# A change to a kernel

A Trainium2 kernel in Tile. Each change is traced through the code before it is run; then its result is given, and at the end why.

## The inputs

From the reference program:

~~~python
D_MODEL = 1024
BATCH = 1
SEQ = 1024
DEPTH = 2
BLOCK = 128
A_HEADS = 8
A_HEAD_DIM = 64
A_WIDTH = A_HEADS * A_HEAD_DIM
DILATED = ((128, 1), (512, 4), (2048, 16))
B_WIDTH = D_MODEL - A_WIDTH
SCONV_WIDTH = 3
IN_SPLITS = (A_WIDTH, A_WIDTH, A_WIDTH, B_WIDTH, B_WIDTH, B_WIDTH)
IN_WIDTH = sum(IN_SPLITS)
RET_HEADS = 4
RET_KDIM = D_MODEL // RET_HEADS
RET_VDIM = 2 * D_MODEL // RET_HEADS
RET_CHUNK = 128
ROPE_BASE = 10000.0
D_FF = 2816
FFN_CONV_WIDTH = 3
EPS = 1e-6
N_EVEN = (DEPTH + 1) // 2
N_ODD = DEPTH // 2
kernel_name = "hybrid_dilated_shortconv_retention_trunk"
_drawn_inputs = setup_inputs
def setup_inputs(seed: int = 0) -> dict:
    key = jax.random.key(seed)
    ks = jax.random.split(key, 24)
    nrm = lambda k, shape, s: jax.random.normal(k, shape, jnp.float32) * s
    gain = lambda k, shape: 1.0 + 0.02 * jax.random.normal(k, shape, jnp.float32)
    D = D_MODEL
    return {
        "x": jax.random.normal(ks[0], (BATCH, SEQ, D), jnp.float32),
        "even_norm": gain(ks[1], (N_EVEN, D)),
        "even_w_in": nrm(ks[2], (N_EVEN, D, IN_WIDTH), D ** -0.5),
        "even_q_gain": gain(ks[3], (N_EVEN, A_HEAD_DIM)),
        "even_k_gain": gain(ks[4], (N_EVEN, A_HEAD_DIM)),
        "even_sconv_w": nrm(ks[5], (N_EVEN, SCONV_WIDTH, B_WIDTH), SCONV_WIDTH ** -0.5),
        "even_w_out": nrm(ks[6], (N_EVEN, A_WIDTH + B_WIDTH, D), (A_WIDTH + B_WIDTH) ** -0.5),
        "odd_norm": gain(ks[7], (N_ODD, D)),
        "ret_wq": nrm(ks[8], (N_ODD, D, RET_HEADS * RET_KDIM), D ** -0.5),
        "ret_wk": nrm(ks[9], (N_ODD, D, RET_HEADS * RET_KDIM), D ** -0.5),
        "ret_wv": nrm(ks[10], (N_ODD, D, RET_HEADS * RET_VDIM), D ** -0.5),
        "ret_wg": nrm(ks[11], (N_ODD, D, RET_HEADS * RET_VDIM), D ** -0.5),
        "ret_gn_gain": gain(ks[12], (N_ODD, RET_HEADS, RET_VDIM)),
        "ret_wo": nrm(ks[13], (N_ODD, RET_HEADS * RET_VDIM, D), (RET_HEADS * RET_VDIM) ** -0.5),
        "ffn_norm": gain(ks[14], (DEPTH, D)),
        "ffn_w_up": nrm(ks[15], (DEPTH, D, 2 * D_FF), D ** -0.5),
        "ffn_conv_w": nrm(ks[16], (DEPTH, FFN_CONV_WIDTH, 2 * D_FF), FFN_CONV_WIDTH ** -0.5),
        "ffn_w_down": nrm(ks[17], (DEPTH, D_FF, D), D_FF ** -0.5),
    }
def setup_inputs(seed=0):
    import zlib
    import numpy as np
    out = dict(_drawn_inputs(seed))
    spreads = {}
    factors = {'even_q_gain': 8.0,
     'even_k_gain': 8.0,
     'odd_norm': 3.258,
     'ret_gn_gain': 6.847,
     'ffn_norm': 2.822}
    for name, (base, spread) in spreads.items():
        noise = np.random.default_rng([zlib.crc32(name.encode()), seed]).standard_normal(out[name].shape)
        drawn = base * np.exp(spread * noise) if base else spread * noise
        out[name] = __import__('jax').numpy.asarray(drawn.astype(out[name].dtype))
    for name, factor in factors.items():
        out[name] = (out[name] * factor).astype(out[name].dtype)
    return out
~~~

## The kernel

This version passes the check below. Parts that the changes do not touch are left out, as marked.

~~~python
from itertools import chain
import numpy as np
import concourse.bass as bass
import concourse.tile as tile
from concourse import mybir
F32 = mybir.dt.float32
F32R = mybir.dt.float32r
AF = mybir.ActivationFunctionType
ALU = mybir.AluOpType
P = 128
T = 1024
D = 1024
NT = T // P
KT = D // P
HALF = 512
DFF = 2816
NFF = DFF // P
AH = 8
EPS = 1e-6
RAW = 5
HL = 7
KH = NFF // 2
AHEAD = 2
LOADS = 4
FILL = (1, 2)
PLAN = "s0 g0 q0 s1 q1 r0 t0 s2 q2 c0 g1 r1 s3 q3 t1 c1 g2 h1 r2 t2 h1 c2 g3 r3 h1 t3 h1 c3 h4"
PLAN_LATE = "d1 t0 d1 c0 r1 d1 t1 d1 c1 d2 q2 h1 r2 d1 t2 d1 q3 h1 c2 r3 h1 t3 h1 c3 h4"
PLAN_DOWN = (
    "a0 d2 a1 d2 a2 d2 a3 d2 A0 d3 b0 b1 B0 A1 B1",
    "d1 t0 d1 c0 d4 t1 c1 d3 h1 d2 b2 A2 B2 b3 h1 t2 c2 h2 A3 B3 t3 c3 h4",
)
SFILL = ((1, 1, 2), (1, 0, 2))
OFILL = ((0, 1, 1, 0), (1, 1, 1, 0))
PAIRS = (((0, 2), (1, 3), (4, 6), (5, 7)), ((0, 4), (1, 5), (2, 6), (3, 7)))
ORDER = tuple(t for p in PAIRS[0] for t in p)
PASSES = ((0, 0), (0, 1), (1, 0))
def _constants():
    ident = np.eye(P, dtype=np.float32)
    delta = np.arange(P)[:, None] - (np.arange(T)[None, :] - (T - P))
    count = np.zeros((P, T), np.int64)
    for window, dil in ((128, 1), (512, 4), (2048, 16)):
        count += (delta >= 0) & (delta % dil == 0) & (delta // dil <= window // dil)
    mask = np.where(count > 0, np.log(np.maximum(count, 1)), -1e30).astype(np.float32)
    tri = np.ones((P, HALF), np.float32)
    tri[:, :P] = np.triu(np.ones((P, P), np.float32))
    half = 128
    inv = np.float32(10000.0) ** (-np.arange(half, dtype=np.float32) / np.float32(half))
    ang = (np.arange(T, dtype=np.float32)[:, None] * inv[None, :]).astype(np.float32).astype(np.float64)
    cos, sin = np.cos(ang).T, np.sin(ang).T
    rot = np.zeros((4, 2, P, 4, HALF), np.float32)
    t = np.arange(T, dtype=np.float64)
    for h in range(4):
        lg = np.log1p(-(2.0 ** (-5.0 - h)))
        dq, dk = np.exp(lg * (t - HALF)), np.exp(lg * (HALF - t)) / 16.0
        for i, tab in enumerate((cos * dq, sin * dq, cos * dk, sin * dk)):
            for s in range(2):
                rot[h, s, :, i, :] = tab[:, s * HALF : (s + 1) * HALF]
    return {"c_ident": ident, "c_mask": mask, "c_tri": tri, "c_rot": rot}
def trunk(tc, a):
    nc = tc.nc
    act, dve, pool, pe, sync = nc.scalar, nc.vector, nc.gpsimd, nc.tensor, nc.sync
    PSUM = bass.MemoryType.PSUM
    uid = [0]
    def nm(s):
        uid[0] += 1
        return f"{s}_{uid[0]}"
    class Pool:
        def __init__(self, name, side="left", space=None):
            kw = {} if space is None else {"space": space}
            if space is None:
                kw["reuse_waits"] = "tile"
            self.cm = tc.tile_pool(name=nm(name), bufs=1, side=side, **kw)
            self.p = self.cm.__enter__()
        def tile(self, shape, tag, bufs=1, dt=F32):
            return self.p.tile(shape, dt, tag=tag, name=nm(tag), bufs=bufs)
        def close(self):
            self.cm.__exit__(None, None, None)
    def psum_pool(name):
        return Pool(name, space=PSUM)
    def f(ap):
        return ap.bitcast(F32)
    def split(hi, lo, src, eng=None):
        act.copy(hi, src)
        (eng or pool).tensor_tensor(lo, src, f(hi), ALU.subtract)
    cp = Pool("cp")
    wp = Pool("wp")
    xp = Pool("xp")
    sm = Pool("sm")
    ident = cp.tile([P, P], "ident")
    mhalf = cp.tile([P, 8], "mhalf")
    cols = cp.tile([P, 30], "cols")
    qgain = cp.tile([P, 1], "qgain")
    xb = xp.tile([P, NT, D], "xb")
    def load(src, n=512):
        raw = wp.tile([P, 512], "raw", RAW)
        sync.dma_start(out=raw if n == 512 else raw.rearrange("p (a n) -> p a n", n=n), in_=src)
        return raw
    def hilo(src, into=None, eng=None):
        hl = wp.tile([P, 2, 512], "hl", HL, F32R) if into is None else into
        split(hl[:, 0, :], hl[:, 1, :], src, eng)
        return hl
    def col_block(w, c0, half):
        return load(w[half * 512 : (half + 1) * 512, c0 : c0 + P].rearrange("(a p) n -> p a n", p=P), P)
    def row_block(w, r, c0):
        return load(w[r * P : (r + 1) * P, c0 : c0 + 512])
    def w_cols(w, c0):
        b = [hilo(col_block(w, c0, i)) for i in range(2)]
        return lambda s, k: b[k // 4][:, s, (k % 4) * P : (k % 4 + 1) * P]
    def w_rows(w, r):
        return [hilo(row_block(w, r, hf * 512)) for hf in range(2)]
    def rsqrt_mean(out, ss, n, width):
        pool.tensor_scalar(out, ss, 1.0 / n, EPS, ALU.mult, ALU.add)
        pool.tensor_tensor(out, out, mhalf[:, :width], ALU.pow)
    def row_gains(g, parts):
        for i, t in enumerate(parts):
            sync.dma_start(out=t, in_=g[0:1, i * HALF : (i + 1) * HALF].to_broadcast([P, HALF]))
        return parts
    def inverse_rms(xt, junk):
        ss = sm.tile([P, 1], "ss", 4)
        act.activation(junk, xt, AF.Square, accum_out=ss)
        r = sm.tile([P, 1], "rr", 8)
        rsqrt_mean(r, ss, D, 1)
        return r
    def normed(xt, r, g, xn):
        for i in range(2):
            cs = slice(i * HALF, (i + 1) * HALF)
            dve.scalar_tensor_tensor(xn[:, cs], xt[:, cs], r, g[i], ALU.mult, ALU.mult)
        return xn
    def turn(xn, h, bank):
        pt = bank()
        for k in range(4):
            pe.transpose(pt[:, k * P : (k + 1) * P], xn[:, (4 * h + k) * P : (4 * h + k + 1) * P], ident)
        return pt.rearrange("p (k t) -> p k t", k=4)
    def combine(n, pts, xc, t12, t34):
        ts = slice(n * P, (n + 1) * P)
        b11, b12, b21, b22 = pts
        t1, t2, t3, t4 = (
            t[:, i * HALF : (i + 1) * HALF].rearrange("p (k t) -> p k t", k=4) for t in (t12, t34) for i in range(2)
        )
        def put(b, src, eng):
            split(xc[b][:, 0, :, ts], xc[b][:, 1, :, ts], src, eng)
        act.copy(t4, b12)
        dve.tensor_tensor(t1, t4, b11, ALU.subtract)
        put(0, b11, dve)
        dve.tensor_tensor(t3, b22, t4, ALU.subtract)
        dve.tensor_tensor(t2, b22, t1, ALU.subtract)
        put(2, b22, dve)
        dve.tensor_tensor(t4, t2, b21, ALU.subtract)
        put(1, b21, dve)
        for b, t in ((3, t1), (5, t3), (4, t2), (6, t4)):
            put(b, t, pool)
    def combine_psum(n, pts, xc, t23, b12):
        ts = slice(n * P, (n + 1) * P)
        p11, p12, p21, p22 = pts
        t2, t3, b12 = (t.rearrange("p (k t) -> p k t", k=4) for t in (t23[:, :HALF], t23[:, HALF:], b12[:, :HALF]))
        def put(b, src, eng=dve):
            split(xc[b][:, 0, :, ts], xc[b][:, 1, :, ts], src, eng)
        act.copy(b12, p12)
        put(0, p11)
        dve.tensor_tensor(t3, p22, b12, ALU.subtract)
        put(5, t3, pool)
        dve.tensor_tensor(t2, t3, p11, ALU.add)
        put(4, t2, pool)
        dve.tensor_tensor(p11, b12, p11, ALU.subtract)
        put(2, p22)
        put(1, p21)
        put(3, p11)
        dve.tensor_tensor(p21, t2, p21, ALU.subtract)
        put(6, p21)
    def strassen(w, c1, c2, xc, fp, banks, out, spare=None, lay=0):
        np_ = len(banks)
        width = HALF // np_
        subs = {11: pool, 12: pool, 22: pool} if np_ == 1 else {}
        def product(u, hl, b, first=True):
            for k in range(4):
                for i, (ws, xs) in enumerate(PASSES):
                    pe.matmul(
                        u, hl[:, ws, k * P : (k + 1) * P], xc[b][:, xs, k, cols_],
                        start=(first and k == 0 and i == 0), stop=(k == 3 and i == 2), skip_group_check=True,
                    )
        def half(u, i):
            if lay:
                return u.rearrange("p (b a t) -> p b a t", a=2, b=2)[:, i, ps_ : ps_ + 2 // np_, :]
            return u.rearrange("p (a b t) -> p a b t", a=2, b=2)[:, ps_ : ps_ + 2 // np_, i, :]
        def v(u):
            return u.rearrange("p (a t) -> p a t", t=256)
        def s_tile():
            return fp.tile([P, 512], "s", 3)
        hl = {}
        def weights(name, src, into=None):
            if name not in hl:
                hl[name] = hilo(src, into, subs.get(name, dve))
        for n, bank in enumerate(banks):
            cols_, ps_ = slice(n * width, (n + 1) * width), n
            if n == 0:
                a11 = col_block(w, c1, 0)
                weights(11, a11)
                a21, a22 = col_block(w, c2, 0), col_block(w, c2, 1)
                s1, s2, s3 = s_tile(), s_tile(), s_tile()
                dve.tensor_tensor(s1, a21, a22, ALU.add)
                dve.tensor_tensor(s2, s1, a11, ALU.subtract)
                dve.tensor_tensor(s3, a11, a21, ALU.subtract)
                a12 = col_block(w, c1, 1)
                weights(12, a12)
                if np_ == 2:
                    yield
                u1, u2 = fp.tile([P, T], "u", 4), fp.tile([P, T], "u", 4)
            x, y, wb, z = (bank()[:, :width] for _ in range(4))
            product(x, hl[11], 0)
            act.copy(half(u1, 0), v(x))
            if n == 0:
                weights(22, a22)
            yield
            product(y, hl[12], 1)
            dve.tensor_tensor(half(u1, 0), half(u1, 0), v(y), ALU.add)
            if n == 0:
                weights("s2", s2)
            yield
            product(wb, hl[22], 6)
            if n == 0:
                weights("s1", s1)
                s4 = s_tile()
                dve.tensor_tensor(s4, a12, s2, ALU.subtract)
            yield
            product(x, hl["s2"], 4, False)
            act.copy(half(u1, 1), v(x))
            if n == 0:
# ... lines 228 to 244 left out
    def sweep(lhs, ws, tiles, bank, after=None):
# ... lines 246 to 260 left out
    def run(gen):
        for _ in gen:
            pass
    xtp = Pool("xtp")
    xT = xtp.tile([P, 2, KT, T], "xT", dt=F32R)
    vp = Pool("vp")
    vf = vp.tile([P, NT, HALF], "vf")
    np_ = Pool("nrm", "right")
    w_in = a["even_w_in"][0]
    def load_x(t):
        sync.dma_start(out=xb[:, t, :], in_=a["x"][0, t * P : (t + 1) * P, :])
    load_x(0)
    sync.dma_start(out=ident, in_=a["c_ident"])
    g0 = row_gains(a["even_norm"][0:1], [np_.tile([P, HALF], f"g{i}") for i in range(2)])
    load_x(1)
    r0 = np_.tile([P, P], "r0")
    sync.dma_start(out=r0[0:12, :], in_=a["even_sconv_w"][0].rearrange("k (j c) -> (k j) c", c=P))
    sync.dma_start(out=r0[12:28, :], in_=a["ret_gn_gain"][0].rearrange("h (j c) -> (h j) c", c=P))
    for i, g in enumerate((a["even_q_gain"], a["even_k_gain"])):
        for j in range(2):
            act.dma_start(out=r0[28 + i : 29 + i, j * 64 : (j + 1) * 64], in_=g)
    for t in range(2, 4):
        load_x(t)
# ... lines 284 to 288 left out
    def sconv(k, j):
        return cols[:, 4 * k + j : 4 * k + j + 1]
    def gncol(h, j):
        return cols[:, 12 + 4 * h + j : 13 + 4 * h + j]
    ps = psum_pool("ps1")
    def n_bank():
        return ps.tile([P, 512], "n", 4)
    def n_rows(t):
        xn = np_.tile([P, D], "xn", 2)
        return normed(xb[:, t, :], inverse_rms(xb[:, t, :], xn), g0, xn)
    xn = n_rows(0)
    for t in range(NT):
# ... lines 301 to 308 left out
    pc = n_bank()
    pe.transpose(pc[:, :30], r0[:30, :], ident[:30, :30])
    dve.tensor_copy(cols, pc[:, :30])
    dve.tensor_scalar(qgain, cols[:, 28:29], cols[:, 29:30], 0.125, ALU.mult, ALU.mult)
    def natural(w, c0, half, banks):
        for k in range(KT):
            hl = early.pop(0) if early else hilo(row_block(w, k, c0))
            for t in range(4):
                t0 = (half * 4 + t) * P
                for i, (xs, ws) in enumerate(PASSES):
                    pe.matmul(
                        banks[t], xT[:, xs, k, t0 : t0 + P], hl[:, ws, :],
                        start=(k == 0 and i == 0), stop=(k == KT - 1 and i == 2),
                    )
    flip = [0]
    def four_banks():
        flip[0] ^= 1
        return [ps.tile([P, 512], "nu"[flip[0]], 4) for _ in range(4)]
    xq = xb.rearrange("p (c two) d -> p c two d", two=2)
    for isk in (1, 0):
        for half in range(2):
            banks = four_banks()
            natural(w_in, 512 * isk, half, banks)
            for t in range(4):
                tt = half * 4 + t
                sq = np_.tile([P, 512], "sq", 2)
                act.activation(sq, banks[t], AF.Square)
                ss = np_.tile([P, AH], "ss8", 4)
                dve.tensor_reduce(ss, sq.rearrange("p (h d) -> p h d", h=AH), mybir.AxisListType.X, ALU.add)
                r = np_.tile([P, AH], "rr8", 4)
# ... lines 339 to 354 left out
    msk = tp.tile([P, T], "msk")
    sync.dma_start(out=msk, in_=a["c_mask"])
    def halves(w, c0):
        hl = w_cols(w, c0)
        for hf in range(2):
            u = ps.tile([P, 512], "u", 2)
            for k in range(KT):
                for i, (ws, xs) in enumerate(PASSES):
                    pe.matmul(
                        u, hl(ws, k), xT[:, xs, k, hf * 512 : (hf + 1) * 512],
                        start=(k == 0 and i == 0), stop=(k == KT - 1 and i == 2),
                    )
                yield None
            yield slice(hf * 512, (hf + 1) * 512), u
    def gated_conv(c):
        z = tp.tile([P, T], "z")
# ... lines 371 to 386 left out
    def bank5():
        return ps.tile([P, 512], "s", 5)
    def softmax(qk, qb, fill):
        prs, mx = {}, {}
        tiles = (2 * qb, 2 * qb + 1)
        for i in tiles:
            prs[i] = [tp.tile([P, T], "p", 6) for _ in range(2)]
            mx[i] = [None, None]
        def parts(k0):
            return [(i, min(512, (i + 1) * P - k0)) for i in tiles]
        def scores(group):
            sp = [bank5() for _ in range(2)]
            c = 0
            for i, k0, n in group:
                for j, (qs, ks) in enumerate(PASSES):
                    for h in range(2):
                        hs = slice(h * 64, h * 64 + 64)
                        pe.matmul(
                            sp[h][:, c : c + n], qk[hs, 0, qs, i * P : (i + 1) * P], qk[hs, 1, ks, k0 : k0 + n],
                            start=(j == 0), stop=(j == 2), skip_group_check=True,
                        )
                c += n
            return sp
        def masked(group, sp):
            c = 0
            for i, k0, n in group:
                for h in range(2):
                    m2 = tp.tile([P, 1], "mx", 8)
                    m0 = T - (i + 1) * P + k0
                    dve.tensor_tensor_reduce(
                        prs[i][h][:, k0 : k0 + n], sp[h][:, c : c + n], msk[:, m0 : m0 + n], 1.0,
                        -3e38 if mx[i][h] is None else mx[i][h], ALU.add, ALU.max, m2,
                    )
                    mx[i][h] = m2
                c += n
# ... lines 422 to 429 left out
        for i in tiles:
            nk = (i + 1) * P
            for h in range(2):
                pr_ = prs[i][h]
                ng = tp.tile([P, 1], "ng", 4)
                dve.tensor_scalar(ng, mx[i][h], -1.0, None, ALU.mult)
                dn = tp.tile([P, 1], "dn", 4)
                act.activation(pr_[:, :nk], pr_[:, :nk], AF.Exp, bias=ng, accum_out=dn)
                rd = tp.tile([P, 1], "rd", 4)
# ... lines 439 to 442 left out
    def weigh(probs, vh, st, head, qb, fill):
        h0 = head * 64
        pv = ps.tile([P, 256], "pv")
        def product(ph, blocks):
            for kb, col, n in blocks:
                for s in range(2):
                    pe.matmul(
                        pv[:, 256 - n :], vh[:, kb, head].rearrange("p s d -> p (s d)"),
                        ph[:, s, col : col + n], start=(kb == 0 and s == 0), stop=(kb == 2 * qb + 1 and s == 1),
                    )
        held = None
        for kg in range(qb + 1):
# ... lines 455 to 462 left out
            ph = tp.tile([P, 2, 512], "ph", 2, dt=F32R)
# ... lines 464 to 471 left out
        tmp = tp.tile([64, 256], "pvt", 2)
        act.copy(tmp, pv[64:128, :])
        dve.tensor_tensor(st[h0 : h0 + 64, qb * 256 : (qb + 1) * 256], pv[0:64, :], tmp, ALU.add)
    def heads(pr, fill):
        qk = tp.tile([P, 2, 2, T], "qk", dt=F32R)
# ... lines 477 to 491 left out
    def values(pr):
        vh = tp.tile([P, NT, 2, 2, 64], "vh", dt=F32R)
        vs = vf[:, :, pr * P : (pr + 1) * P].rearrange("p t (h d) -> p t h d", h=2)
        act.copy(vh[:, :, :, 0, :], vs)
        dve.tensor_tensor(vh[:, :, :, 1, :], vs, f(vh[:, :, :, 0, :]), ALU.subtract)
        return vh
    w_out = a["even_w_out"][0]
    mix = {}
    def gather(js, into, src=None):
        for j in js:
            if j == 4:
                hl = [mix["mp"].tile([P, T], "u", 5, F32R) for _ in range(2)]
            else:
                t = into.tile([P, 2, T], "h" if j == 6 else f"ab{j}", dt=F32R)
                hl = [t[:, s, :] for s in range(2)]
            split(*hl, xb[:, j, :] if src is None else src, dve if j in (1, 5, 0, 6) else None)
            mix[j] = hl
            if src is None:
                load_x(j)
    def project(js, tiles, bank, after=None):
        return sweep(
            [lambda s, t, h=mix[j]: h[s][:, t * P : (t + 1) * P] for j in js],
            [w_rows(w_out, (j // 2) + (4 if j % 2 else 0)) for j in js], tiles, bank, after,
        )
    def u_bank():
        return ps.tile([P, 512], "u", 2)
# ... lines 518 to 533 left out
    def fill(n):
        for _ in range(n):
            next(steps, None)
    units = [(pr, qb) for pr in range(4) for qb in range(4)]
    st3 = tp.tile([P, T], "st3")
    at = {"heads": 1, "values": 1, "pairs": 0}
    qk, vh = heads(0, lambda n: None), values(0)
    held = softmax(qk, 0, lambda n: None)
# ... lines 542 to 566 left out
    def o_bank():
        return ps.tile([P, 512], "o", 4)
    def b_bank():
        return ps.tile([P, 512], "b", 4)
# ... lines 571 to 574 left out
    def open_xc(order=(2, 5, 3, 4, 6, 1, 0)):
        for b in order:
            xcp[b] = Pool("xc", "right")
    def close_xc(*parts):
        for b in parts:
            xcp[b].close()
    def xc_tiles():
        return [xcp[b].tile([P, 2, 4, HALF], "xc", dt=F32R) for b in range(7)]
    open_xc()
    def u_tile():
        return mp.tile([P, T], "u", 5)
    def h_tile():
        return mp.tile([P, 2, T], "h", dt=F32R)
    class Norming:
        def __init__(self, g, lay=0, spread=False):
            self.spread = spread
            self.g = row_gains(g, [wk.tile([P, HALF], "g", 2) for _ in range(2)])
            self.pairs = PAIRS[lay]
            self.r, self.rows, self.pts = {}, {}, {}
        def gain(self, t):
            u = self.rows[t] = u_tile()
            for i in range(2):
                cs = slice(i * HALF, (i + 1) * HALF)
                pool.tensor_tensor(u[:, cs], xb[:, t, cs], self.g[i], ALU.mult)
        def play(self, plan, xc=None, sweep=None, head=None):
            for what, n in plan.split():
                n = int(n)
                if what in "sdh":
                    for _ in range(2 if what == "s" else n):
                        next(head if what == "h" else sweep)
                elif what in "qab":
                    for i in {"q": (0, 1), "a": (0,), "b": (1,)}[what]:
                        t = self.pairs[n][i]
                        self.r[t] = inverse_rms(xb[:, t, :], wk.tile([P, T], "s", 3, mybir.dt.bfloat16))
                elif what == "g":
                    for t in self.pairs[n]:
                        self.gain(t)
                elif what in "rAB":
                    for i in {"r": (0, 1), "A": (0,), "B": (1,)}[what]:
                        t = self.pairs[n][i]
                        if not self.spread:
                            self.rows[t] = normed(xb[:, t, :], self.r[t], self.g, u_tile())
                        elif i:
                            dve.tensor_scalar(self.rows[t], self.rows[t], self.r[t], None, ALU.mult)
                        else:
                            act.mul(self.rows[t], self.rows[t], self.r[t])
                elif what == "t":
                    self.pts[n] = [turn(self.rows[t], h, b_bank) for h in range(2) for t in self.pairs[n]]
                else:
                    (combine_psum if self.spread else combine)(n, self.pts[n], xc, u_tile(), u_tile())
    def first_block(w, c1, c2, xc, lay=0):
        us = []
        def spare():
            return h_tile().rearrange("p s (a n) -> p (s a) n", a=2)[:, :2, :]
        return strassen(w, c1, c2, xc, Both, (o_bank, b_bank), us, spare, lay), us
    class Both:
        @staticmethod
        def tile(shape, tag, bufs):
            return u_tile() if tag == "u" else wk.tile(shape, tag, bufs)
    xc = xc_tiles()
    nrm = Norming(a["ffn_norm"][0:1], spread=True)
    head = first_block(a["ffn_w_up"][0], 0, NFF * P, xc)
    nrm.play(PLAN, xc, project((4, 6), ORDER, o_bank), head[0])
    dp = Pool("dp", space=bass.MemoryType.DRAM)
    hs = dp.tile([NFF, P, T], "hs")
    ts = dp.tile([KH, P, HALF], "ts")
    def down_steps(w):
# ... lines 642 to 644 left out
        def rows(j, k):
            if len(pools) == 1 and k == 3:
                close_xc(6, 4, 3, 5, 2)
                pools.append(Pool("qb"))
            t = pools[-1].tile([P, T], "h", 6 if k < 3 else 2 * KH - 6)
            sync.dma_start(out=t, in_=hs[j * KH + k])
            return t
        def raw():
            return wp.tile([P, HALF], "raw", RAW)
        def rhs(i, j, k):
            return row_block(w, i * KH + k, j * HALF)
        def hl_tile():
            count[0] += 1
            if count[0] % 5 < 3:
                return wp.tile([P, 2, 512], "hl", HL, F32R)
            return mp.tile([P, 2, 512], "u", 5, F32R)
        def both(src, eng=dve):
            return hilo(src, hl_tile(), eng)
        def s_tile():
            return wk.tile([P, HALF], "s", 3)
        def add(o, x, y, op):
            dve.tensor_tensor(o, x, y, op)
            return o
        def load_12(k):
            left[k], right[k] = rows(0, k), rows(1, k)
            return rhs(0, 0, k), rhs(1, 0, k)
        def make_12(k, b11, b21):
            a11, a21, a12, a22 = (t[k][:, i * HALF : (i + 1) * HALF] for t in (left, right) for i in range(2))
            p1 = both(a11), both(b11)
            s1 = kept[k] = pools[k >= 3].tile([P, HALF], "s1", 3 if k < 3 else KH - 3)
            add(s1, a21, a22, ALU.add)
            p2 = both(a12), both(b21)
            add(a21, a11, a21, ALU.subtract)
            return [p1, p2]
        def load_56(k):
            return rhs(0, 0, k), rhs(0, 1, k), rhs(1, 1, k)
        def make_56(k, b11, b12, b22):
            a11, s1 = left[k][:, :HALF], kept[k]
            t1 = add(s_tile(), b12, b11, ALU.subtract)
            p5 = both(s1), both(t1)
            add(s1, s1, a11, ALU.subtract)
            t2 = add(a11, b22, t1, ALU.subtract)
            return [p5, (both(s1), both(t2))]
        def load_37(k):
            return rhs(1, 1, k), rhs(0, 1, k), rhs(1, 0, k)
        def make_37(k, b22, b12, b21):
            a12, s3 = right[k][:, :HALF], left[k][:, HALF:]
            s4 = add(a12, a12, kept[k], ALU.subtract)
            p3 = both(s4), both(b22)
            t3 = add(s_tile(), b22, b12, ALU.subtract)
            p7 = both(s3), both(t3)
            t4 = left[k][:, :HALF]
            add(t4, b21, t4, ALU.subtract)
            act.dma_start(out=ts[k], in_=t4)
            return [p3, p7]
        pair = []
        def quarter(src, k):
            if k % 2 == 0:
                pair.append(wp.tile([P, 2, 512], "hl", HL, F32R))
            hl = pair[-1][:, :, k % 2 * 256 : k % 2 * 256 + 256]
            split(hl[:, 0, :], hl[:, 1, :], src, dve)
            return hl
        def load_4(k):
            return ()
        def make_4(k):
            return [(quarter(right[k][:, HALF : HALF + 256], k), hilo(left[k][:, :HALF], None, dve))]
        def load_4b(k):
            t4, a22 = raw(), raw()
            sync.dma_start(out=t4, in_=ts[k])
            sync.dma_start(out=a22[:, :256], in_=hs[KH + k, :, HALF + 256 : T])
            return t4, a22
        def make_4b(k, t4, a22):
            return [(quarter(a22[:, :256], k), hilo(t4, None, dve))]
        x, y = [o_bank() for _ in range(4)], [b_bank() for _ in range(4)]
        def product(l, r, banks, cols, start, stop):
            for o, c in zip(banks, cols):
                for i, (ls, ws) in enumerate(PASSES):
                    pe.matmul(
                        o, l[:, ls, c * P : (c + 1) * P], r[:, ws, :],
                        start=(start and i == 0), stop=(stop and i == 2), skip_group_check=True,
                    )
        def evict(banks, t0, j):
            for n, o in enumerate(banks):
                c = xb[:, t0 + n, j * HALF : (j + 1) * HALF]
                dve.tensor_tensor(c, c, o, ALU.add)
        four, two = range(4), range(2)
        groups = (
            (load_12, make_12, [(x, four, True), (y, four, True)], [(y, 0, 0), (x, 0, 0)]),
            (load_56, make_56, [(y, four, True), (x, four, False)], [(y, 4, 1), (x, 0, 1)]),
            (load_37, make_37, [(y, four, False), (x, four, False)], [(y, 0, 1), (x, 4, 1)]),
            (load_4, make_4, [(x[:2], two, False)], [(x[:2], 4, 0)]),
# ... lines 736 to 760 left out
    def ffn(l, xc, head, lay, tail):
        w_up, w_down = a["ffn_w_up"][l], a["ffn_w_down"][l]
        cc = wk.tile([P, 132], "cc")
        cw = a["ffn_conv_w"][l].rearrange("k (j c) -> k j c", c=P)
        def conv_columns():
            rows = u_tile()
            sync.dma_start(out=rows[:88, :P], in_=cw[0:2].rearrange("k j c -> (k j) c"))
            sync.dma_start(out=rows[:44, P : 2 * P], in_=cw[2])
            pc = o_bank()
            pe.transpose(pc[:, :88], rows[:88, :P], ident[:88, :88])
            pe.transpose(pc[:, 88:132], rows[:44, P : 2 * P], ident[:44, :44])
            dve.tensor_copy(cc, pc[:, :132])
        def wcol(k, j):
            return cc[:, 44 * k + j : 44 * k + j + 1]
        def conv(j, us):
            cs = u_tile(), u_tile()
            for jj, u, c in ((NFF + j, us[1], cs[1]), (j, us[0], cs[0])):
                act.mul(c, u, wcol(2, jj))
                for d in (1, 2):
                    dve.scalar_tensor_tensor(c[:, d:], u[:, :-d], wcol(2 - d, jj), c[:, d:], ALU.mult, ALU.add)
            act.activation(cs[0], cs[0], AF.Silu)
            dve.tensor_tensor(cs[0], cs[0], cs[1], ALU.mult)
            return cs[0]
        held = []
        def store():
            for j, h in held:
                act.dma_start(out=hs[j], in_=h)
            held.clear()
        done = [0]
        def advance(n):
            for _ in range(n):
                next(d[0])
            done[0] += n
        def until(g):
            advance(LOADS + g * KH - done[0])
# ... lines 796 to 816 left out
    def to_ret(until, down):
        until(3)
        nrm = Norming(a["odd_norm"][0:1], 1)
        nrm.play(PLAN_DOWN[0], sweep=down)
        open_xc((6, 2, 5, 3, 4, 1, 0))
        nxt["xc"] = xc_tiles()
        nxt["head"] = first_block(a["ret_wq"][0], 0, P, nxt["xc"], 1)
        nrm.play(PLAN_DOWN[1], nxt["xc"], down, nxt["head"][0])
    ffn(0, xc, head, 0, to_ret)
    qscr = dp.tile([16, P, 2, 2, HALF], "qscr")
    kscr = dp.tile([4, P, 2, HALF], "kscr")
    scr = dp.tile([16, P, T], "scr")
    vscr = dp.tile([8, P, 2, 4, HALF], "vscr")
    xc = nxt["xc"]
    def values_block(h):
        w = a["ret_wv"][0]
        extra = f(h_tile()).rearrange("p s (a n) -> p (s a) n", a=2)
        def part(i, j, q):
            r, c = j * HALF + q * 256, h * HALF + i * 256
            return load(w[r : r + 256, c : c + 256].rearrange("(a p) n -> p a n", p=P), 256)
        hl = {}
        def weights(name, srcs, eng=dve):
            hl[name] = [hilo(t, None, eng) for t in srcs]
        def banks(kind):
            return [kind() for _ in range(2)]
        def product(u, name, b, first=True):
            for k in range(4):
                for t in range(4):
                    ts, c = slice(t * P, (t + 1) * P), t % 2 * 256
                    for i, (xs, ws) in enumerate(PASSES):
                        pe.matmul(
                            u[t // 2][:, c : c + 256], xc[b][:, xs, k, ts],
                            hl[name][k // 2][:, ws, k % 2 * 256 : k % 2 * 256 + 256],
                            start=(first and k == 0 and i == 0 and t % 2 == 0), stop=(k == 3 and i == 2),
                            skip_group_check=True,
                        )
        def copy(u, bs):
            for i, o in enumerate(bs):
                act.copy(u[:, i * HALF : (i + 1) * HALF], o)
        def add(u, bs, op=ALU.add):
            for i, o in enumerate(bs):
                c = u[:, i * HALF : (i + 1) * HALF]
                dve.tensor_tensor(c, c, o, op)
        def put(u, i, half):
            hi = u_tile().bitcast(F32R)
            for n in range(2):
                c = slice(n * HALF, (n + 1) * HALF)
                act.copy(hi[:, c], u[:, c])
                dve.tensor_tensor(u[:, c].bitcast(F32R), u[:, c], f(hi[:, c]), ALU.subtract)
            for n, t in enumerate((f(hi), u)):
                act.dma_start(
                    out=vscr[2 * h + half, :, n, :, i * 256 : (i + 1) * 256], in_=t.rearrange("p (t c) -> p t c", t=4)
                )
        s1, s2, s3 = ([wk.tile([P, HALF], "s", 3), extra[:, n, :]] for n in range(3))
# ... lines 871 to 908 left out
        yield
        product(z, "s4", 2, False)
        add(u12, z)
        put(u12, 0, 1)
        weights("22", [part(1, 1, q) for q in range(2)], pool)
        yield
        wb = banks(o_bank)
        product(wb, "22", 6)
        add(u21, wb, ALU.subtract)
        put(u21, 1, 0)
        yield
    def rotated(h, s, us):
        for half in range(2):
            tab = u_tile().rearrange("p (a t) -> p a t", a=2)
            sync.dma_start(out=tab, in_=a["c_rot"][h, half, :, 2 * s : 2 * s + 2, :])
            cs, sn = tab[:, 0, :], tab[:, 1, :]
            u0, u1 = (u[:, half * HALF : (half + 1) * HALF] for u in us)
            hl = h_tile().rearrange("p s (a t) -> p s a t", a=2)
            for i, (x, y) in enumerate(((u0, cs), (u1, sn), (u0, sn), (u1, cs))):
                dve.tensor_tensor(f(hl[:, i // 2, i % 2]), x, y, ALU.mult)
            dve.tensor_tensor(u0, f(hl[:, 0, 0]), f(hl[:, 0, 1]), ALU.subtract)
            dve.tensor_tensor(u1, f(hl[:, 1, 0]), f(hl[:, 1, 1]), ALU.add)
            for i, u in enumerate((u0, u1)):
                split(hl[:, 0, i], hl[:, 1, i], u, dve)
                if s == 1 and half == 0:
                    act.dma_start(out=kscr[h, :, i], in_=u)
            act.dma_start(out=qscr[4 * h + 2 * half + s], in_=f(hl))
    rt = {}
    wo = a["ret_wo"][0]
    def fetch_q(h, half):
        q = rt[0].tile([P, 2, 2, HALF], "q", 2, dt=F32R)
        sync.dma_start(out=f(q), in_=qscr[4 * h + 2 * half])
        return q
    def fetch_k(h, half):
        k, kf = rt[1].tile([P, 2, 2, HALF], "k", dt=F32R), None
        sync.dma_start(out=f(k), in_=qscr[4 * h + 2 * half + 1])
        if half == 0:
            kf = rt[1].tile([P, 2, HALF], "kf")
            sync.dma_start(out=kf, in_=kscr[h])
        return k, kf
    SOFF = (0, 512, 896, 1152)
    def scores(q, k):
        sT = rt[3].tile([P, 2, 1280], "sT", dt=F32R)
        for j in range(4):
            n = HALF - j * P
            b = b_bank()
            for d in range(2):
                for i, (ks, qs) in enumerate(PASSES):
                    pe.matmul(
                        b[:, :n], k[:, ks, d, j * P : (j + 1) * P], q[:, qs, d, j * P :],
                        start=(d == 0 and i == 0), stop=(d == 1 and i == 2),
                    )
            t = wk.tile([P, HALF], "s", 3)
            dve.tensor_tensor(t[:, :n], b[:, :n], unit0["tri"][:, :n], ALU.mult)
            split(sT[:, 0, SOFF[j] : SOFF[j] + n], sT[:, 1, SOFF[j] : SOFF[j] + n], t[:, :n], (pool, dve)[j % 2])
        return sT
    def key_rows(kf):
        kn = rt[3].tile([P, 4, HALF], "ky", dt=F32R).rearrange("p t (s d) -> p t s d", s=2)
        for t in range(4):
            pt = b_bank()
            for d in range(2):
                pe.transpose(pt[:, d * P : (d + 1) * P], kf[:, d, t * P : (t + 1) * P], ident)
            act.copy(kn[:, t, 0, :], pt[:, :256])
            dve.tensor_tensor(kn[:, t, 1, :], pt[:, :256], f(kn[:, t, 0, :]), ALU.subtract)
        return kn
    def first_state(kn, v):
        pd = [o_bank(), o_bank()]
        for t in range(4):
            for d in range(2):
                for i, (ks, vs) in enumerate(PASSES):
                    pe.matmul(
                        pd[d], kn[:, t, ks, d * P : (d + 1) * P], v[:, vs, t, :],
                        start=(t == 0 and i == 0), stop=(t == 3 and i == 2),
                    )
        st = rt[3].tile([P, 2, 2, HALF], "st", dt=F32R)
        for d in range(2):
            act.copy(st[:, 0, d, :], pd[d])
            dve.tensor_tensor(st[:, 1, d, :], pd[d], f(st[:, 0, d, :]), ALU.subtract)
        return st
    def outputs(half, q, v, sT, st):
        y = f(rt[3].tile([P, 4, HALF], "ky", dt=F32R))
        held = []
        def scale(t, o, mv, r):
            dve.tensor_scalar(y[:, t, :], o, mv[:, 0:1], r, ALU.subtract, ALU.mult)
        for t in range(4):
            o = b_bank()
            terms = [(sT[:, :, SOFF[j] + (t - j) * P : SOFF[j] + (t - j + 1) * P], v[:, :, j, :]) for j in range(t + 1)]
            if half:
                terms += [(q[:, :, d, t * P : (t + 1) * P], st[:, :, d, :]) for d in range(2)]
            for n, (l, r) in enumerate(terms):
                for i, (ls, rs) in enumerate(PASSES):
                    pe.matmul(
                        o, l[:, ls, :], r[:, rs, :], start=(n == 0 and i == 0), stop=(n == len(terms) - 1 and i == 2)
                    )
            bs, mv, r = rt[3].tile([P, 6], "bs", 3), rt[3].tile([P, 2], "mv", 3), sm.tile([P, 1], "rr", 8)
            dve.bn_stats(bs, o)
            dve.bn_aggr(mv, bs)
            rsqrt_mean(r, mv[:, 1:2], 1, 1)
            held.append((t, o, mv, r))
            fill(OFILL[half][t])
            if t:
                scale(*held.pop(0))
        return y, lambda: scale(*held.pop(0))
    def gated(h, y, gt, last):
        if last:
            t = h_tile()
            yT = [t[:, :, i * HALF : (i + 1) * HALF] for i in range(2)]
            yT += [u_tile().bitcast(F32R).rearrange("p (s t) -> p s t", s=2) for _ in range(2)]
        else:
            t = [yp.tile([P, 2, 2, HALF], f"y{i}", dt=F32R) for i in range(2)]
            yT = [t[c // 2][:, :, c % 2] for c in range(4)]
        for c in range(4):
            pt = b_bank()
            for t in range(4):
                pe.transpose(pt[:, t * P : (t + 1) * P], y[:, t, c * P : (c + 1) * P], ident)
            dve.scalar_tensor_tensor(gt[:, c, :], pt, gncol(h, c), gt[:, c, :], ALU.mult, ALU.mult)
            split(yT[c][:, 0], yT[c][:, 1], gt[:, c, :], (pool, dve)[c % 2])
        return yT
    def wo_sweep(half, h, yT, g, tiles, after=None):
        def lhs(j):
            return lambda s, t: yT[2 * g + j][:, s, (t - 4 * half) * P : (t - 4 * half + 1) * P]
        return sweep(
            [lhs(j) for j in range(2)], [w_rows(wo, h * 4 + 2 * g + j) for j in range(2)], tiles, o_bank, after
        )
    def fetch_v(h, half, queue=act):
        v = rt[4 if half else 2].tile([P, 2, 4, HALF], "v", dt=F32R)
        for s in range(2):
            queue.dma_start(out=f(v[:, s]), in_=vscr[2 * h + half, :, s])
        return v
    def fetch_g(h, half):
        t, ts = rt[3].tile([P, 4, HALF], "gt"), slice(half * HALF, (half + 1) * HALF)
        sync.dma_start(out=t, in_=scr[4 * h : 4 * h + 4, :, ts].rearrange("a p t -> p a t"))
        return t
    unit0 = {}
    def last_block(steps):
        yield next(steps)
        close_xc(0)
        rt[0] = Pool("rt0")
        unit0["q"] = fetch_q(0, 0)
        unit0["tri"] = wk.tile([P, HALF], "g", 2)
        sync.dma_start(out=unit0["tri"], in_=a["c_tri"])
        yield next(steps)
        close_xc(1)
        rt[1] = Pool("rt1")
        unit0["k"] = fetch_k(0, 0)
        yield next(steps)
        close_xc(4)
        rt[2] = Pool("rt2")
        unit0["v"] = fetch_v(0, 0, sync)
        yield from steps
        close_xc(3, 5, 2, 6)
        rt[3] = Pool("rt3")
        rt[4] = Pool("rt4")
    blocks = [((("ret_wq", 0), b_bank), (("ret_wg", 0), o_bank), (("ret_wk", 0), b_bank), (("ret_wg", 2), o_bank), None)] * 4
    for h in range(4):
        for n, block in enumerate(blocks[h]):
            if block is None:
                run(last_block(values_block(h)) if h == 3 else values_block(h))
                continue
            (name, i), kind = block
            c0 = (h * (4 if name == "ret_wg" else 2) + i) * P
            us = []
            steps = strassen(a[name][0], c0, c0 + P, xc, Both, (kind,), us, lay=1)
            if h == n == 0:
                steps, us = nxt["head"]
            run(steps)
            if name != "ret_wg":
                rotated(h, int(name == "ret_wk"), us)
                continue
            for j, u in enumerate(us):
                act.activation(u, u, AF.Silu)
                act.dma_start(out=scr[4 * h + i + j], in_=u)
    yp = Pool("yp")
    units = [(h, half) for h in range(4) for half in range(2)]
    q, (k, kf) = unit0["q"], unit0["k"]
    v, gt = unit0["v"], fetch_g(0, 0)
    steps = iter(())
    for n, (h, half) in enumerate(units):
        more = n + 1 < len(units)
        sT = scores(q, k)
        fill(SFILL[half][0])
        if half == 0:
            kn = key_rows(kf)
            fill(SFILL[half][1])
            st = first_state(kn, v)
        if more:
            q2, (k, kf) = fetch_q(*units[n + 1]), fetch_k(*units[n + 1])
        y, finish = outputs(half, q, v, sT, st)
        if more:
            q = q2
            fill(SFILL[half][2])
            v = fetch_v(*units[n + 1])
        finish()
        if more:
            run(steps)
        else:
            fill(2)
        yT = gated(h, y, gt, not more)
        if not more:
            run(steps)
            nrm = Norming(a["ffn_norm"][1:2])
            nrm.play("q0 r0 q1")
        if more:
            gt = fetch_g(*units[n + 1])
            tiles = range(4 * half, 4 * half + 4)
            steps = chain(*[wo_sweep(half, h, yT, g, tiles) for g in range(2)])
    for p in (yp, rt[4], rt[3], rt[2], rt[1], rt[0]):
        p.close()
    open_xc()
    xc = xc_tiles()
    head = first_block(a["ffn_w_up"][1], 0, NFF * P, xc)
    nrm.play(PLAN_LATE, xc, chain(*[wo_sweep(half, h, yT, g, ORDER[4:]) for g in range(2)]), head[0])
    def to_out(until, down):
        def put(t, cs=slice(0, D)):
            sync.dma_start(out=a["out"][0, t * P : (t + 1) * P, cs], in_=xb[:, t, cs])
        until(3)
        next(down)
        next(down)
        for t in range(4):
            put(t)
            next(down)
        for t in (6, 7):
            put(t, slice(HALF, D))
        for _ in range(5):
            next(down)
        next(down)
        next(down)
        for t in (4, 5):
            put(t)
        run(down)
        for t in (6, 7):
            put(t, slice(0, HALF))
    ffn(1, xc, head, 0, to_out)
    for p in (ps, dp, wk, mp, sm, xp, wp, cp):
        p.close()
_INS = [
    "x", "even_norm", "even_w_in", "even_q_gain", "even_k_gain", "even_sconv_w", "even_w_out",
    "odd_norm", "ret_wq", "ret_wk", "ret_wv", "ret_wg", "ret_gn_gain", "ret_wo",
    "ffn_norm", "ffn_w_up", "ffn_conv_w", "ffn_w_down",
]
def kernel(**inputs):
    import concourse.bacc as bacc
    from concourse.bass_utils import run_bass_kernel_spmd
    nc = bacc.Bacc("TRN2", target_bir_lowering=False, num_devices=1, dynamic_dma_scratch_size=1024)
    arrays, aps = {}, {}
    for name, v in [(n, inputs[n]) for n in _INS] + list(_constants().items()):
        v = np.ascontiguousarray(v)
        arrays[f"in_{name}"] = v
        aps[name] = nc.dram_tensor(f"in_{name}", v.shape, mybir.dt.from_np(v.dtype), kind="ExternalInput").ap()
    aps["out"] = nc.dram_tensor("out_0", (1, T, D), F32, kind="ExternalOutput").ap()
    with tile.TileContext(nc) as tc:
        trunk(tc, aps)
    r = run_bass_kernel_spmd(nc, [arrays], core_ids=[0])
    return r.results[0]["out_0"]
~~~

## The check

Each version is built for the chip and then run in the instruction-level simulator with its race detector on. The run must end, and the outputs must be finite and agree with the reference within bounds. A version can fail by a data race, a semaphore race, a deadlock, NaN or inf, wrong values, a read of memory that it has not written, or a refusal by the build. The simulator fills memory that was never written with NaN and refuses most reads of bytes that still belong to an earlier tile. Tile gives a tile its slot at its first write; tiles of one tag take their slots in the order in which the code first writes them, while other ready work may be reordered; a deadlock over slots is found when the kernel is built.

## Change 1, to the kernel above

~~~diff
--- before.py
+++ after.py
@@ -24,7 +24,7 @@
 LOADS = 4
 FILL = (1, 2)
 PLAN = "s0 g0 q0 s1 q1 r0 t0 s2 q2 c0 g1 r1 s3 q3 t1 c1 g2 h1 r2 t2 h1 c2 g3 r3 h1 t3 h1 c3 h4"
-PLAN_LATE = "d1 t0 d1 c0 r1 d1 t1 d1 c1 d2 q2 h1 r2 d1 t2 d1 q3 h1 c2 r3 h1 t3 h1 c3 h4"
+PLAN_LATE = "d1 t0 g1 d1 c0 r1 d1 t1 d1 c1 g2 d2 q2 h1 r2 g3 d1 t2 d1 q3 h1 c2 r3 h1 t3 h1 c3 h4"
 PLAN_DOWN = (
     "a0 d2 a1 d2 a2 d2 a3 d2 A0 d3 b0 b1 B0 A1 B1",
     "d1 t0 d1 c0 d4 t1 c1 d3 h1 d2 b2 A2 B2 b3 h1 t2 c2 h2 A3 B3 t3 c3 h4",
@@ -1106,8 +1106,8 @@
         yT = gated(h, y, gt, not more)
         if not more:
             run(steps)
-            nrm = Norming(a["ffn_norm"][1:2])
-            nrm.play("q0 r0 q1")
+            nrm = Norming(a["ffn_norm"][1:2], spread=True)
+            nrm.play("g0 q0 r0 q1")
         if more:
             gt = fetch_g(*units[n + 1])
             tiles = range(4 * half, 4 * half + 4)
~~~

### Trace

1. The hunks.
 - `PLAN_LATE` gains `g1` after `t0`, `g2` after `c1` and `g3` after `r2`. Each `g` takes two tiles of tag "u" (5 slots in `mp`), reads `xb` and is written by Pool.
 - The last-unit `Norming` becomes `spread=True`. `g0` precedes `q0`; `r` scales in place, and `c` calls `combine_psum` on "u" tiles and "b" banks (4).

2. Operands. `gain` is a Pool multiply of SBUF `xb` by SBUF `self.g[i]` into SBUF. `act.mul` and `dve.tensor_scalar` take `self.r[t]`, a [P,1] scalar. `combine_psum` writes `p11` and `p21` as fp32 through VectorE, which the Trainium skill's PSUM page allows. Each DVE subtract there has to be checked for two PSUM inputs: outside `put`, `p22, b12`, `t3, p11`, `b12, p11` and `t2, p21` each have one, and those in `put` subtract the SBUF `hi` from `src`, so have at most one. Legality closes.

3. Is every row scaled after it exists? `g0` fills `rows[0]` and `rows[2]`, `q0` gives `r`, and `r0` scales in place. `g1` precedes `r1`, `g2` precedes `r2`, and `g3` precedes pair 3's `r3`. The names exist.

4. What do the `d` steps complete? The sweeps are `wo_sweep(..., g, ORDER[4:])` for g = 0, 1, with `ORDER[4:]` = 4, 6, 5, 7. The body of `sweep` is partly left out. In `PLAN`, four `s` entries of two steps each serve eight tiles, so a step is one tile. `PLAN_LATE` has 1+1+1+1+2+1+1 = 8 steps for two sweeps of four tiles, which agrees. Thus d1 to d4 are g=0, and d5 to d8 are g=1 on tiles 4, 6, 5, 7.

5. Is `g2` reading finished rows? Before it come d1, d1, d1, d1: four steps. Tiles 4 and 6 get their last contribution in d5 and d6, the `d2` that follows `g2`. So `gain(4)` and `gain(6)` read `xb` without the g=1 half of head 3, while `q2` computes `r` from the full rows. `g3` comes after six steps, yet tiles 5 and 7 finish in d7 and d8. This gives finite wrong numbers if the kernel builds. `g1` reads tiles 1 and 3, which `run(steps)` already covered.

6. Now the "u" slots. `gated(..., last)` takes two u tiles for `yT[2]` and `yT[3]`, read only by the g=1 sweep through d8. Then `g0` takes rows 0 and 2: four live. `t0` transposes them and frees both. `g1` takes rows 1 and 3: four live again (yT2, yT3, row1, row3). `c0` calls `u_tile(), u_tile()`: `act.copy(b12, p12)` takes the fifth slot, and `dve.tensor_tensor(t3, p22, b12, ...)` is the first write of `t23`, which needs a sixth. Previously rows 1 and 3 came after `c0`, so five sufficed.

7. Can row1 or row3 leave first? Their last readers are the transposes of `t1`, which write four "b" banks. `pts[0]` holds all four. Without `t23`, only `p12` has all its reads possible: `p22` is read by the `t3` subtract, `p11` by the `t2` add, and `p21` by the final subtract. One bank frees. row1 needs the first and third banks of `t1`, row3 the second and fourth, so neither leaves.

8. Can yT2 and yT3 leave first by reordering d5 to d8 ahead of `c0`? A step on one tile covers 1024 columns, thus two 512-column "o" banks, by bank size; "o" has 4. The matmuls of d5 and d6 fill four banks. d7 needs d5's banks evicted into `xb[:, 4, :]`. That write follows the read by `gain(4)` of `g2`, traced earlier. `gain(4)` first writes a "u" tile, whose turn comes after `t23`. So `t23` waits for yT2/yT3, they wait for d7 and d8, those wait for d5's eviction, that waits for `g2`, and `g2` waits for `t23`. The ring is closed.

9. Does `head` or "hl" offer another exit? The head's first `h1` comes after `g2` in trace order and releases no older u tile. The "hl" tiles (7 slots, eight for the two sweeps) need only d1 to d4 to move on. The "g" tag has two slots; `tri` is last read in the final `scores`, before `Norming` uses them. Nothing here frees a u slot.

10. Weighing. The slot ring of steps 6 to 8 needs six u tiles where five exist and does not depend on engine timing; it is met when the kernel is built. The stale gains of step 5 would yield wrong values only afterwards. The unseen body of `sweep` leaves some doubt about its bank count. The forecast is a slot deadlock.

Verdict before the run: it deadlocks (chance of passing: 3 in 100).

### Result

The version deadlocked.

~~~text
DeadlockException: Deadlock detected!
Tile u_3271_18015 (needed by I-18020, InstTensorTensor from kernel.py::160) is waiting for a slot of tag 'u' of pool 'mp_988' (bufs=5); all of that tag's slots are held by u_3205_17781, u_3206_17782, u_3267_17993, u_3268_17996, u_3272_18016.
Tile b_3276_18059 (needed by I-18060, InstMatmult from kernel.py::132) is waiting for a slot of tag 'b' of pool 'ps3_1048' (bufs=4); all of that tag's slots are held by b_3263_17973, b_3265_17983, b_3266_17988, b_3275_18054.
Tile raw_3351_18551 (needed by I-18552, InstDMACopy from kernel.py::96) is waiting for a slot of tag 'raw' of pool 'wp_2' (bufs=5); all of that tag's slots are held by raw_3295_18161, raw_3297_18166, raw_3298_18168, raw_3302_18176, raw_3349_18546.
Tile o_3306_18189 (needed by I-18190, InstMatmult from kernel.py::252) is waiting for a slot of tag 'o' of pool 'ps3_1048' (bufs=4); all of that tag's slots are held by o_3285_18117, o_3286_18125, o_3287_18133, o_3288_18141.
If the tiles on a line above must be live at the same time, raise bufs= for their tag or give some of them another tag.
  line 1159, in kernel: with tile.TileContext(nc) as tc:
~~~

## Trying a fix

Step 6 found it: u_3271 is `t23` of `c0`; the five holders are yT2 and yT3 (u_3205, u_3206), rows 1 and 3 (u_3267, u_3268) and `b12` (u_3272). `g1` must follow `c0`. Step 5's early `g2` and `g3` must follow d6 and d8.

~~~diff
--- before.py
+++ after.py
@@ -25,5 +25,5 @@
 FILL = (1, 2)
 PLAN = "s0 g0 q0 s1 q1 r0 t0 s2 q2 c0 g1 r1 s3 q3 t1 c1 g2 h1 r2 t2 h1 c2 g3 r3 h1 t3 h1 c3 h4"
-PLAN_LATE = "d1 t0 g1 d1 c0 r1 d1 t1 d1 c1 g2 d2 q2 h1 r2 g3 d1 t2 d1 q3 h1 c2 r3 h1 t3 h1 c3 h4"
+PLAN_LATE = "d1 t0 d1 c0 g1 r1 d1 t1 d1 c1 d2 g2 q2 h1 r2 d1 t2 d1 q3 h1 c2 g3 r3 h1 t3 h1 c3 h4"
 PLAN_DOWN = (
     "a0 d2 a1 d2 a2 d2 a3 d2 A0 d3 b0 b1 B0 A1 B1",
~~~

At `c0` the live "u" tiles are yT2, yT3, `b12` and `t23`: four of five. `g2` now follows six sweep steps, so tiles 4 and 6 are final; `g3` follows all eight and comes after `c2`, leaving room beside the head's own "u" tiles. Rows take slots where the passing version's `r` took them, except that `g2` precedes the first `h1`, which takes none before its yield. Left-out lines keep a small risk of another slot ring. Chance of passing: 88 in 100.

The patched version passed the check.

The run confirms that the new order clears the slot ring and that the values stay within bounds; the patched version was not run on a chip. It cures the fault by moving the three gains alone. `g1` and `g3` now stand directly before `r1` and `r3`, so that lead in the plan is given up; `g2` keeps `q2` and `h1` between. Moving `g1` alone, or `g2` and `g3` alone, was not tested.

## Why change 1 failed

The deciding rule comes from the stated check: a tile gets its slot at its first write, and tiles of one tag are first written in code order. The old `PLAN_LATE` was safe because no row of pair 1 was written before both temporaries of `c0`, and because rows 4 and 6 were read after six sweep steps, rows 5 and 7 after eight.

On a chip. The build stops while the instructions are being ordered, so no program exists and nothing reaches a chip.

The trace in hindsight. Steps 6 to 8 decided it, and the message bears them out. One slip is in step 2: "Each DVE subtract" lists `t3, p11`, which is `ALU.add`; it has one PSUM input all the same. Step 8 took the two "o" banks per step from sizes, with `sweep` partly left out; the four held "o" tiles and the waiting fifth fit that count. Step 5's stale gains are real in the order of change 1. The patched version lacks this fault, with `g2` after six steps and `g3` after eight. The values of the failing order were never computed, since the build stopped first.

To carry over. When a plan string allocates row tiles earlier, recount every live tile of that tag at each later first write, including tiles an unfinished sweep still reads. Check also that each early read of `xb` follows the last sweep step that adds to its row.
